# A change to a kernel

A Trainium2 kernel in Tile for eight cores. Each change is traced through the code before it is run; then its result is given, and at the end why.

## The inputs

From the reference program:

~~~python
D_MODEL = 1024
BATCH = 1
SEQ = 256
DEPTH = 2
N_A = DEPTH // 2
N_B = DEPTH - N_A
GLA_HEADS = 4
GLA_KD = D_MODEL // 2
GLA_VD = D_MODEL
GLA_DK = GLA_KD // GLA_HEADS
GLA_DV = GLA_VD // GLA_HEADS
GLA_RANK = 16
GLA_TAU = 16.0
GLA_CHUNK = 64
FOX_HEADS = 16
FOX_HEAD_DIM = 64
FOX_WIDTH = FOX_HEADS * FOX_HEAD_DIM
FOX_BLOCK = 128
D_FF = 2816
PLE_DIM = 256
LN_EPS = 1e-5
DEEPNORM_ALPHA = (2 * DEPTH) ** 0.25
DEEPNORM_BETA = (8 * DEPTH) ** -0.25
kernel_name = "yoco_gla_fox_macaron_deepnorm"
_drawn_inputs = setup_float32
def setup_float32(seed: int = 0) -> dict:
    key = jax.random.key(0)
    ks = jax.random.split(key, 32)
    f32 = jnp.float32
    def nrm(k, shape, fan_in, scale=1.0):
        return jax.random.normal(k, shape, f32) * (scale * fan_in ** -0.5)
    def gain(k, shape):
        return 1.0 + 0.02 * jax.random.normal(k, shape, f32)
    def bias(k, shape):
        return 0.02 * jax.random.normal(k, shape, f32)
    gla_in_width = 2 * GLA_KD + 2 * GLA_VD + GLA_RANK
    return {
        "x": jax.random.normal(ks[0], (BATCH, SEQ, D_MODEL), f32),
        "p": jax.random.normal(ks[1], (DEPTH, BATCH, SEQ, PLE_DIM), f32),
        "ffn1_w_in": nrm(ks[2], (DEPTH, D_MODEL, 2 * D_FF), D_MODEL),
        "ffn1_w_out": nrm(ks[3], (DEPTH, D_FF, D_MODEL), D_FF, DEEPNORM_BETA),
        "ln1_g": gain(ks[4], (DEPTH, D_MODEL)),
        "ln1_b": bias(ks[5], (DEPTH, D_MODEL)),
        "gla_w_in": nrm(ks[6], (N_A, D_MODEL, gla_in_width), D_MODEL),
        "gla_w_a2": nrm(ks[7], (N_A, GLA_RANK, GLA_KD), GLA_RANK),
        "gla_b_a": bias(ks[8], (N_A, GLA_KD)),
        "gla_gn_g": gain(ks[9], (N_A, GLA_VD)),
        "gla_gn_b": bias(ks[10], (N_A, GLA_VD)),
        "gla_w_o": nrm(ks[11], (N_A, GLA_VD, D_MODEL), GLA_VD, DEEPNORM_BETA),
        "fox_w_kvf": nrm(ks[12], (D_MODEL, 2 * FOX_WIDTH + FOX_HEADS), D_MODEL),
        "fox_b_f": 2.0 + 2.0 * jax.random.uniform(ks[13], (FOX_HEADS,), f32),
        "fox_w_in": nrm(ks[14], (N_B, D_MODEL, 2 * FOX_WIDTH), D_MODEL),
        "fox_w_o": nrm(ks[15], (N_B, FOX_WIDTH, D_MODEL), FOX_WIDTH, DEEPNORM_BETA),
        "ln2_g": gain(ks[16], (DEPTH, D_MODEL)),
        "ln2_b": bias(ks[17], (DEPTH, D_MODEL)),
        "ffn2_w_in": nrm(ks[18], (DEPTH, D_MODEL, 2 * D_FF), D_MODEL),
        "ffn2_w_out": nrm(ks[19], (DEPTH, D_FF, D_MODEL), D_FF, DEEPNORM_BETA),
        "ple_w_gate": nrm(ks[20], (DEPTH, D_MODEL, D_MODEL), D_MODEL),
        "ple_w_proj": nrm(ks[21], (DEPTH, PLE_DIM, D_MODEL), PLE_DIM, DEEPNORM_BETA),
        "ln3_g": gain(ks[22], (DEPTH, D_MODEL)),
        "ln3_b": bias(ks[23], (DEPTH, D_MODEL)),
    }
def setup_float32(seed=0):
    import zlib
    import numpy as np
    out = dict(_drawn_inputs(seed))
    spreads = {}
    factors = {'gla_w_a2': 2.913,
     'gla_b_a': 8.0,
     'gla_gn_g': 26.735,
     'gla_gn_b': 27.406,
     'fox_b_f': 30.576}
    for name, (base, spread) in spreads.items():
        noise = np.random.default_rng([zlib.crc32(name.encode()), seed]).standard_normal(out[name].shape)
        drawn = base * np.exp(spread * noise) if base else spread * noise
        out[name] = __import__('jax').numpy.asarray(drawn.astype(out[name].dtype))
    for name, factor in factors.items():
        out[name] = (out[name] * factor).astype(out[name].dtype)
    return out
def setup_inputs():
    return {k: jnp.asarray(v).astype(jnp.bfloat16) for k, v in setup_float32(0).items()}
~~~

## The kernel

This version passes the check below. Lines that stand in the diff are not repeated here, as marked.

~~~python
import heapq
from concourse import mybir
import concourse.bass as bass
from concourse.masks import make_identity, make_lower_triangular, make_upper_triangular
G = [list(range(8))]
AF = mybir.ActivationFunctionType
OP = mybir.AluOpType
BF = mybir.dt.bfloat16
F32 = mybir.dt.float32
I32 = mybir.dt.int32
CORES = ("core_a", "core_b", "hbm")
# ... lines 12 to 18 stand in the diff
        "ffn2_w_out": (None, CORES, None),
        "gla_w_o": (None, CORES, None),
        "fox_w_o": (None, CORES, None),
        "gla_gn_g": (None, CORES),
        "gla_gn_b": (None, CORES),
        "ple_w_gate": (None, None, CORES),
        "ple_w_proj": (None, None, CORES),
    }
class Kernel:
    def __init__(self, tc, ins, outs):
        self.tc, self.nc, self.ins, self.out = tc, tc.nc, ins, outs[0]
    def load(self, eng, out, in_):
        ins = eng.dma_start(out=out, in_=in_)
        lst = self.loads
        if eng is self.nc.sync and self.window and len(lst) >= self.window:
            self.tc.add_manual_dep(
                ins.ins, lst[-self.window].ins.name,
                mybir.DependencyInfo(mybir.DependencyClass.Sync, mybir.DependencyReason.DATA),
                reason="load window")
        if eng is self.nc.sync:
            lst.append(ins)
        return ins
    def load_ffn(self, name, l, w, wo):
        nc, ins = self.nc, self.ins
        src = ins[name + "_w_in"][l].rearrange("(p k) n -> p k n", p=128)
        for k in range(0, 8, 2):
            self.load(nc.sync, w[:, k:k + 2, 0, 0:352], src[:, k:k + 2, bass.ds(self.pS * 352, 352)])
            self.load(nc.sync, w[:, k:k + 2, 1, 0:352], src[:, k:k + 2, bass.ds(self.pS * 352 + 2816, 352)])
        so = ins[name + "_w_out"][l]
        for b in range(2):
            self.load(nc.sync, wo[:, b, :], so[b * 128:(b + 1) * 128, :])
        self.load(nc.sync, wo[0:96, 2, :], so[256:352, :])
    def build(self):
        tc, nc, ins = self.tc, self.nc, self.ins
        self.loads, self.window = [], 8
        with tc.sbuf_pool(name="const", bufs=1) as cp, tc.sbuf_pool(name="work", bufs=2) as wp, \
                tc.psum_pool(name="psum", bufs=1) as pp:
# ... lines 56 to 67 stand in the diff
            for i in range(3):
                for j, s in enumerate("gb"):
                    nc.scalar.dma_start(out=self.lnp[:, i, j, :, :], in_=ins[f"ln{i+1}_{s}"].rearrange("l (p k) -> p l k", p=128))
# ... lines 71 to 80 stand in the diff
            self.window = 4
            self.gq = T([128, 8, 128], BF, "gq")
            self.gk = T([128, 8, 128], BF, "gk")
            self.gr = T([128, 8, 128], BF, "gr")
            self.gv = T([128, 8, 256], BF, "gv")
            self.load(nc.sync, self.gr[:], gw[:, :, bass.ds(self.pS * 128 + 2048, 128)])
            self.load(nc.sync, self.gq[:], gw[:, :, bass.ds(hS * 128, 128)])
            self.load(nc.sync, self.gk[:], gw[:, :, bass.ds(hS * 128 + 512, 128)])
            for k in range(0, 8, 4):
                self.load(nc.sync, self.gv[:, k:k + 4], gw[:, k:k + 4, bass.ds(hS * 256 + 1024, 256)])
            self.gwo = T([128, 1024], BF, "gwo")
            self.load(nc.sync, self.gwo[:], ins["gla_w_o"][0])
            self.wgate = T([128, 2, 1024], BF, "wgate")
            self.wproj = T([128, 2, 256], BF, "wproj")
            self.p_sb = T([128, 2, 2, 256], BF, "p_sb")
            self.load(nc.sync, self.p_sb[:].rearrange("t l h n -> t (l h) n"), ins["p"].rearrange("l o (h t) n -> t (l o h) n", t=128))
            self.load(nc.sync, self.wproj[:], ins["ple_w_proj"].rearrange("l (p k) n -> p l (k n)", p=128))
            self.load(nc.sync, self.wgate[:, 0], ins["ple_w_gate"][0].rearrange("(p k) n -> p (k n)", p=128))
            self.load_ffn("ffn2", 0, self.ffw["20"], self.ffo["20"])
            fk = ins["fox_w_kvf"].rearrange("(p k) n -> p k n", p=128)
            fi = ins["fox_w_in"][0].rearrange("(p k) n -> p k n", p=128)
            self.fk = T([128, 8, 128], BF, "fk")
            self.fv = T([128, 8, 130], BF, "fv")
            self.fq = T([128, 8, 128], BF, "fq")
            self.fg = T([128, 8, 128], BF, "fg")
            self.fwo = T([128, 1024], BF, "fwo")
            self.bfr = T([128, 2], BF, "bfr")
            self.load(nc.sync, self.fv[:, :, 128:130], fk[:, :, bass.ds(self.pS * 2 + 2048, 2)])
            self.load(nc.sync, self.fv[:, :, 0:128], fk[:, :, bass.ds(self.pS * 128 + 1024, 128)])
            self.load(nc.sync, self.fk[:], fk[:, :, bass.ds(self.pS * 128, 128)])
            self.load(nc.sync, self.bfr[:], ins["fox_b_f"][bass.ds(self.pS * 2, 2)].unsqueeze(0).to_broadcast([128, 2]))
            self.load_ffn("ffn1", 1, self.ffw["11"], self.ffo["11"])
            self.load(nc.sync, self.fq[:], fi[:, :, bass.ds(self.pS * 128, 128)])
            self.load(nc.sync, self.fg[:], fi[:, :, bass.ds(self.pS * 128 + 1024, 128)])
            self.load(nc.sync, self.fwo[:], ins["fox_w_o"][0])
            self.load(nc.sync, self.wgate[:, 1], ins["ple_w_gate"][1].rearrange("(p k) n -> p (k n)", p=128))
# ... lines 117 to 122 stand in the diff
            identf = T([128, 128], F32, "identf")
            nc.vector.tensor_copy(identf[:], self.ident[:])
            hi = float(1.4140625)
# ... lines 126 to 131 stand in the diff
            nc.vector.tensor_tensor(self.selw[:], iv[:, 0:4, :], iv[:, 4:8, :], op=OP.add)
            nc.vector.tensor_tensor(self.selw[:, 0:2, :], self.selw[:, 0:2, :], self.selw[:, 2:4, :], op=OP.add)
# ... lines 134 to 139 stand in the diff
            nc.gpsimd.memset(self.tri[:], 1.0)
            nc.gpsimd.affine_select(out=self.tri[:, 0:128], in_=self.tri[:, 0:128], compare_op=OP.is_ge, fill=0.0,
                                    base=0, pattern=[[1, 128]], channel_multiplier=-1)
            self.neg = T([128, 128], BF, "neg")
            nc.gpsimd.memset(self.neg[:], 0.0)
            nc.gpsimd.affine_select(out=self.neg[:], in_=self.neg[:], compare_op=OP.is_ge, fill=NEG,
                                    base=0, pattern=[[-1, 128]], channel_multiplier=1)
            self.rmask = T([128, 128], F32, "rmask")
# ... lines 148 to 190 stand in the diff
        while q:
            t, i = heapq.heappop(q)
            try:
                dt = next(gens[i])
# ... lines 195 to 256 stand in the diff
        pT = self.sb([128, 2, 128], BF, "pT", h)
        tp = self.ps([128, 2, 128], BF, "ptp", "T")
# ... lines 259 to 265 stand in the diff
            nc.tensor.matmul(zp[:, 1, :], pT[:, kb, :], self.wproj[:, l, kb * 128:(kb + 1) * 128], start=(kb == 0), stop=(kb == 1))
        th = self.sb([128, 128], F32, "plth", h)
        nc.scalar.activation(th[:], zp[:, 0, :], AF.Tanh, scale=0.5)
        pl = self.sb([128, 128], BF, "pl", h)
        nc.vector.scalar_tensor_tensor(pl[:], th[:], 1.0, zp[:, 1, :], op0=OP.add, op1=OP.mult)
# ... lines 271 to 325 stand in the diff
        sem = cc.sems[(s * 2 + h) * 2 + 1]
        ev = self.ag[s][h]
        n = cc.remote_dma_broadcast_einops(ev[:], xn[:].rearrange("p t k -> p (t k)"), remote_sem=sem, repeat="R p f -> S p R f")
        cc.wait_inc(sem, n, acquire=[ev[:]])
# ... lines 330 to 515 stand in the diff
    Kernel(tc, ins, outs).build()
~~~

## The check

Each version is built for the chip and then run in the instruction-level simulator with its race detector on. The run must end, and the outputs must be finite and agree with the reference within bounds. A version can fail by a data race, a semaphore race, a deadlock, NaN or inf, wrong values, a read of memory that it has not written, or a refusal by the build. The simulator fills memory that was never written with NaN and refuses most reads of bytes that still belong to an earlier tile. Tile gives a tile its slot at its first write; tiles of one tag take their slots in the order in which the code first writes them, while other ready work may be reordered; a deadlock over slots is found when the kernel is built.

## Change 1, to the kernel above

~~~diff
--- before.py
+++ after.py
@@ -12,7 +12,8 @@
 ALPHA = 4.0 ** 0.25
 EPS = 1e-5
 NEG = -1.0e9
-MAN = False
+OFF = 5.5
+SETL, SETS = "natural_log_exp_and_others", "silu_and_others"
 def input_shard_spec():
     return {
         "ffn1_w_out": (None, CORES, None),
@@ -56,12 +57,12 @@
             self.cp, self.wp, self.pp = cp, wp, pp
             T = lambda shape, dt, name: cp.tile(shape, dt, name=name)
             self.pS = nc.sync.partition_id()
-            x_sb = [T([128, 1024], BF, f"x_sb{h}") for h in range(2)]
+            x_sb = [self.sb([128, 1024], BF, "part", h) for h in range(2)]
             for h in range(2):
                 nc.scalar.dma_start(out=x_sb[h][:], in_=ins["x"][0, h * 128:(h + 1) * 128, :])
             self.ffw, self.ffo = {}, {}
             for key in ("10", "20", "11", "21"):
-                self.ffw[key] = T([128, 8, 2, 384], BF, f"ffw{key}")
+                self.ffw[key] = T([128, 8, 2, 352], BF, f"ffw{key}")
                 self.ffo[key] = T([128, 3, 1024], BF, f"ffo{key}")
             self.load_ffn("ffn1", 0, self.ffw["10"], self.ffo["10"])
             self.lnp = T([128, 3, 2, 2, 8], BF, "lnp")
@@ -71,10 +72,11 @@
             gw = ins["gla_w_in"][0].rearrange("(p k) n -> p k n", p=128)
             self.wa = T([128, 8, 16], BF, "wa")
             self.load(nc.sync, self.wa[:], gw[:, :, 3072:3088])
-            self.wa2 = T([17, 128], BF, "wa2")
+            self.wa2 = T([16, 128], BF, "wa2")
+            self.ba = T([1, 128], BF, "ba")
             hS = self.pS // 2
             self.load(nc.sync, self.wa2[0:16, :], ins["gla_w_a2"][0][:, bass.ds(hS * 128, 128)])
-            self.load(nc.sync, self.wa2[16:17, :], ins["gla_b_a"][:, bass.ds(hS * 128, 128)])
+            self.load(nc.sync, self.ba[:], ins["gla_b_a"][:, bass.ds(hS * 128, 128)])
             self.gn = T([128, 2], BF, "gn")
             self.load(nc.sync, self.gn[:, 0:1], ins["gla_gn_g"].rearrange("o p -> p o"))
             self.load(nc.sync, self.gn[:, 1:2], ins["gla_gn_b"].rearrange("o p -> p o"))
@@ -117,6 +119,8 @@
             self.load_ffn("ffn2", 1, self.ffw["21"], self.ffo["21"])
             self.pV = nc.vector.partition_id()
             self.pT = nc.tensor.partition_id()
+            warm = T([128, 512], BF, "warm")
+            nc.vector.memset(warm[:], 0.0)
             self.ident = T([128, 128], BF, "ident")
             make_identity(nc, self.ident[:])
             self.ident2 = T([128, 3, 128], BF, "ident2")
@@ -126,6 +130,9 @@
             nc.vector.tensor_scalar(self.ident2[:, 0, :], identf[:], hi, None, op0=OP.mult)
             nc.vector.tensor_scalar(self.ident2[:, 1, :], identf[:], ALPHA - hi, None, op0=OP.mult)
             nc.vector.tensor_scalar(self.ident2[:, 2, :], identf[:], 0.5, None, op0=OP.mult)
+            self.own = T([128, 2, 128], BF, "own")
+            nc.vector.memset(self.own[:], 0.0)
+            nc.vector.tensor_copy(self.own[:, bass.ds(self.pV // 4, 1), :], self.ident2[:, 2:3, :])
             self.sel = T([128, 16], BF, "sel")
             self.selw = T([128, 4, 16], F32, "selw")
             iv = identf[:].rearrange("p (j t) -> p j t", t=16)
@@ -134,6 +141,10 @@
             nc.vector.tensor_tensor(self.sel[:], self.selw[:, 0, :], self.selw[:, 1, :], op=OP.add)
             self.ones = T([128, 128], BF, "ones")
             nc.vector.memset(self.ones[:], 1.0 / 1024.0)
+            self.one = T([1, 128], BF, "one")
+            nc.vector.memset(self.one[:], 1.0)
+            self.eps = T([128, 1], F32, "eps")
+            nc.vector.memset(self.eps[:], EPS)
             self.zeros = T([128, 64], BF, "zeros")
             nc.vector.memset(self.zeros[:], 0.0)
             self.tri = T([128, 256], BF, "tri")
@@ -148,43 +159,48 @@
             nc.gpsimd.memset(self.rmask[:], 1.0)
             nc.gpsimd.memset(self.rmask[:, 0:1], 0.0)
             nc.gpsimd.memset(self.rmask[:, 64:65], 0.0)
-            for key in ("10", "20", "11", "21"):
-                nc.gpsimd.memset(self.ffw[key][:, :, :, 352:384], 0.0)
+            self.jV = (self.pV % 2) * 128
+            self.lnf = T([128, 3, 2, 2, 8], F32, "lnf")
+            nc.vector.tensor_scalar(self.lnf[:, :, 0], self.lnp[:, :, 0], 0.375, None, op0=OP.mult)
+            nc.vector.tensor_copy(self.lnf[:, :, 1], self.lnp[:, :, 1])
             self.gnf = T([128, 2], F32, "gnf")
-            nc.gpsimd.tensor_copy(self.gnf[:], self.gn[:])
             self.bff = T([128, 2], F32, "bff")
-            nc.gpsimd.tensor_copy(self.bff[:], self.bfr[:])
-            self.jV = nc.vector.snap((self.pV % 2) * 128) if False else (self.pV % 2) * 128
-            self.lnf = T([128, 3, 2, 2, 8], F32, "lnf")
-            nc.gpsimd.tensor_copy(self.lnf[:], self.lnp[:])
             self.a2a = [[T([128, 1024], BF, f"a2a{s}_{h}") for h in range(2)] for s in range(6)]
             self.ag = [[T([128, 8, 128], BF, f"ag{s}_{h}") for h in range(2)] for s in range(6)]
             shared = [t[:] for s in range(6) for h in range(2) for t in (self.a2a[s][h], self.ag[s][h])]
             self.kT = T([128, 256], BF, "kT")
             self.vS = [T([128, 128], BF, f"vS{h}") for h in range(2)]
-            self.nl = [T([128, 2, 2], BF, f"nl{h}") for h in range(2)]
+            self.nl = T([128, 2, 2, 2], BF, "nl")
+            self.fl = T([128, 2, 2], F32, "fl")
             self.gstate = T([128, 256], BF, "gstate")
+            self.wz = T([128, 8, 128], BF, "wz")
+            self.stage = [0, 0]
+            E = mybir.EngineType
             with tc.collective(replica_groups=G, shared_outs=shared, sems=24) as cc:
                 self.cc = cc
-                self.x0 = []
-                self.xown = [None, None]
-                for h in range(2):
-                    x0 = T([128, 8, 128], BF, f"x0T{h}")
-                    for k4 in range(2):
-                        ps = pp.tile([128, 4, 128], BF, name="xtp", tag="gu", bufs=4)
-                        for k in range(4):
-                            nc.tensor.transpose(ps[:, k, :], x_sb[h][:, k4 * 4 + k::8], self.ident[:])
-                        if k4 == 0:
-                            nc.vector.tensor_copy(x0[:, 0:4, :], ps[:])
-                        else:
-                            nc.scalar.copy(x0[:, 4:8, :], ps[:])
-                    xo = T([128, 16, 8], BF, f"xown{h}")
-                    nc.vector.tensor_copy(xo[:].rearrange("p t k -> p k t"), x0[:, :, bass.ds(self.pV * 16, 16)])
-                    self.x0.append(x0)
-                    self.xown[h] = xo
-                self.xs = [(lambda k, h=h: self.x0[h][:, k, :]) for h in range(2)]
-                self.pTt = [[None, None], [None, None]]
-                self.merge([self.half(0), self.half(1)], [0.0, 0.01])
+                with tc.manual_schedule(engines={E.PE, E.Activation, E.DVE, E.Pool}):
+                    nc.scalar.preload_act_table_set(SETS)
+                    wps = self.ps([128, 512], F32, "warmp", "T")
+                    for i in range(7):
+                        nc.tensor.matmul(wps[:], warm[:, 0:128], warm[:], start=True, stop=True)
+                    self.x0 = []
+                    self.xown = [None, None]
+                    for h in range(2):
+                        x0 = T([128, 8, 128], BF, f"x0T{h}")
+                        for k4 in range(2):
+                            ps = self.ps([128, 4, 128], BF, "xtp", f"{'XZ'[k4]}{h}")
+                            for k in range(4):
+                                nc.tensor.transpose(ps[:, k, :], x_sb[h][:, k4 * 4 + k::8], self.ident[:])
+                            if k4 == 0:
+                                nc.vector.tensor_copy(x0[:, 0:4, :], ps[:])
+                            else:
+                                nc.scalar.copy(x0[:, 4:8, :], ps[:])
+                        xo = T([128, 16, 8], BF, f"xown{h}")
+                        nc.vector.tensor_copy(xo[:].rearrange("p t k -> p k t"), x0[:, :, bass.ds(self.pV * 16, 16)])
+                        self.x0.append(x0)
+                        self.xown[h] = xo
+                    self.xs = [(lambda k, h=h: self.x0[h][:, k, :]) for h in range(2)]
+                    self.merge([self.half(0), self.half(1), self.prep()], [0.0, OFF, 7.0])
     def merge(self, gens, starts):
         q = [(s, i) for i, s in enumerate(starts)]
         heapq.heapify(q)
@@ -195,62 +211,101 @@
                 heapq.heappush(q, (t + dt, i))
             except StopIteration:
                 pass
+    def prep(self):
+        nc = self.nc
+        nc.gpsimd.tensor_copy(self.gnf[:], self.gn[:])
+        nc.gpsimd.tensor_copy(self.bff[:], self.bfr[:])
+        tp = self.ps([16, 8, 128], BF, "wtp", "T")
+        for k in range(8):
+            nc.tensor.transpose(tp[:, k, :], self.wa[:, k, :], self.ident[:])
+        waT = self.sb([16, 8, 128], BF, "waT", 0)
+        nc.vector.tensor_copy(waT[:], tp[:])
+        yield 0.8
+        for z in range(2):
+            wp = self.ps([128, 4, 128], F32, "wzp", "T")
+            for k in range(4):
+                nc.tensor.matmul(wp[:, k, :], waT[:, z * 4 + k, :], self.wa2[0:16, :], start=True, stop=True)
+            nc.scalar.copy(self.wz[:, z * 4:z * 4 + 4, :], wp[:])
+            yield 0.8
     def half(self, h):
-        yield from self.ffn(h, "10")
+        yield from self.ffn(h, "10", first=True)
+        if h == 1:
+            self.nc.scalar.preload_act_table_set(SETL)
         yield from self.reduce_ln(h, 0, 0, 0)
         yield from self.gla(h)
+        if h == 1:
+            self.nc.scalar.preload_act_table_set(SETS)
         yield from self.reduce_ln(h, 1, 1, 0)
         yield from self.ffn(h, "20", ple=0)
         yield from self.reduce_ln(h, 2, 2, 0)
-        yield from self.kvf(h)
-        yield from self.ffn(h, "11")
+        yield from self.ffn(h, "11", kvf=True)
         yield from self.reduce_ln(h, 3, 0, 1)
         yield from self.fox(h)
+        if h == 1:
+            self.nc.scalar.preload_act_table_set(SETS)
         yield from self.reduce_ln(h, 4, 1, 1)
         yield from self.ffn(h, "21", ple=1)
         yield from self.reduce_ln(h, 5, 2, 1)
         yield from self.store(h)
     def ps(self, shape, dt, name, tag):
-        bufs = {"gu": 4, "Y": 1, "S": 1, "T": 1}[tag]
-        return self.pp.tile(shape, dt, name=name, tag=tag, bufs=bufs)
+        return self.pp.tile(shape, dt, name=name, tag=tag, bufs=1)
     def sb(self, shape, dt, name, h):
         return self.wp.tile(shape, dt, name=name, tag=name + f"_{h}", bufs=1)
-    def ffn(self, h, key, ple=None):
+    def ffn(self, h, key, ple=None, first=False, kvf=False):
         nc = self.nc
         w, wo, xs = self.ffw[key], self.ffo[key], self.xs[h]
-        g = self.ps([128, 3, 128], F32, "ffg", "gu")
-        u = self.ps([128, 3, 128], F32, "ffu", "gu")
-        for k in range(8):
+        sil, hT = [None] * 3, [None] * 3
+        M = (128, 128, 96)
+        sil = [self.sb([128, 128], F32, f"sil{b}", h) for b in range(3)]
+        hT = [self.sb([128, 128], BF, f"hT{b}", h) for b in range(3)]
+        def up(ps, j, b, k, start, stop):
+            c = slice(b * 128, b * 128 + M[b])
+            nc.tensor.matmul(ps[0:M[b], j, :], w[:, k, 0, c], xs(k), start=start, stop=False)
+            nc.tensor.matmul(ps[0:M[b], j + 1, :], w[:, k, 1, c], xs(k), start=False, stop=stop)
+        def act(ps, j, b):
+            m = M[b]
+            nc.scalar.activation(sil[b][0:m], ps[0:m, j, :], AF.Silu)
+            nc.vector.scalar_tensor_tensor(hT[b][0:m], sil[b][0:m], 0.5, ps[0:m, j + 1, :], op0=OP.mult, op1=OP.mult)
+        if first and h == 0:
+            X = self.ps([128, 4, 128], F32, "ffx", f"X{h}")
+            Z = self.ps([128, 2, 128], F32, "ffz", f"Z{h}")
+            for k in range(8):
+                up(Z, 0, 1, k, k == 0, k == 7)
+                for b in ((0, 2) if k < 7 else (2, 0)):
+                    up(X, b, b, k, k + b == 0, k == 7 and b == 0)
+                if k % 2:
+                    yield 1.0
+            act(Z, 0, 1)
+            act(X, 0, 0)
+            yield 0.6
+            act(X, 2, 2)
+            order = (1, 0, 2)
+        else:
             for b in range(3):
-                nc.tensor.matmul(g[:, b, :], w[:, k, 0, b * 128:(b + 1) * 128], xs(k), start=(k + b == 0), stop=(k + b == 9))
-                nc.tensor.matmul(u[:, b, :], w[:, k, 1, b * 128:(b + 1) * 128], xs(k), start=(k + b == 0), stop=(k + b == 9))
-            if k == 3:
-                yield 1.3
-        sil = self.sb([128, 3, 128], F32, "sil", h)
-        nc.scalar.activation(sil[:], g[:], AF.Silu)
-        hT = self.sb([128, 3, 128], BF, "hT", h)
-        nc.vector.scalar_tensor_tensor(hT[:], sil[:], 0.5, u[:], op0=OP.mult, op1=OP.mult)
-        yield 1.3
+                ps = self.ps([128, 2, 128], F32, "ffx", f"{'XZX'[b]}{h}")
+                for k in range(8):
+                    up(ps, 0, b, k, k == 0, k == 7)
+                act(ps, 0, b)
+                yield 0.9
+            order = (0, 1, 2)
         if ple is not None:
             pl = self.ple(h, ple)
-        Y = self.ps([128, 1024], F32, "Y", "Y")
-        def mm(n, b):
-            K = 128 if b < 2 else 96
-            nc.tensor.matmul(Y[:, n * 512:(n + 1) * 512], hT[0:K, b, :], wo[0:K, b, n * 512:(n + 1) * 512],
-                             start=(b == 0), stop=(b == 2))
-        if ple is None:
+            yield 0.3
+        if kvf:
+            self.kvf_f(h)
+        Y = [self.ps([128, 512], F32, f"Y{n}", f"Y{n}") for n in range(2)]
+        for i, b in enumerate(order):
+            if i == 2 and ple is not None:
+                for n in range(2):
+                    nc.tensor.matmul(Y[n][:, bass.ds((self.pT % 4) * 128, 128)], self.own[:, n, :], pl[:], start=False, stop=False)
             for n in range(2):
-                for b in range(3):
-                    mm(n, b)
-        else:
-            for n in range(2):
-                mm(n, 0)
-                mm(n, 1)
-            nc.tensor.matmul(Y[:, bass.ds(self.pT * 128, 128)], self.ident2[:, 2, :], pl[:], start=False, stop=False)
-            mm(0, 2)
-            mm(1, 2)
-        self.evac_send(h, Y)
-        yield 3.5
+                nc.tensor.matmul(Y[n][:], hT[b][0:M[b]], wo[0:M[b], b, n * 512:(n + 1) * 512], start=(i == 0), stop=(i == 2))
+            yield 0.45
+        if kvf and h == 1:
+            nc.scalar.preload_act_table_set(SETL)
+        yield from self.evac_send(h, Y)
+        if kvf:
+            self.kvf(h)
     def ple(self, h, l):
         nc = self.nc
         xs = self.xs[h]
@@ -259,7 +314,7 @@
         for kb in range(2):
             nc.tensor.transpose(tp[:, kb, :], self.p_sb[:, l, h, kb::2], self.ident[:])
         nc.vector.tensor_copy(pT[:], tp[:])
-        zp = self.ps([128, 2, 128], F32, "zp", "gu")
+        zp = self.ps([128, 2, 128], F32, "zp", "T")
         for k in range(8):
             nc.tensor.matmul(zp[:, 0, :], xs(k), self.wgate[:, l, k * 128:(k + 1) * 128], start=(k == 0), stop=(k == 7))
         for kb in range(2):
@@ -271,55 +326,56 @@
         return pl
     def evac_send(self, h, Y):
         nc, cc = self.nc, self.cc
-        s = self.stage[h] if hasattr(self, "stage") else None
-        if not hasattr(self, "stage"):
-            self.stage = [0, 0]
-            s = 0
+        s = self.stage[h]
         part = self.sb([128, 1024], BF, f"part", h)
-        nc.vector.tensor_copy(part[:, 0:512], Y[:, 0:512])
-        nc.scalar.copy(part[:, 512:1024], Y[:, 512:1024])
+        nc.vector.tensor_copy(part[:, 0:512], Y[0][:])
+        nc.scalar.copy(part[:, 512:1024], Y[1][:])
         sem = cc.sems[(s * 2 + h) * 2]
         recv = self.a2a[s][h]
         n = cc.remote_dma_broadcast_einops(recv[:], part[:], remote_sem=sem, rearrange="R (S t) f -> S (R t) f")
         cc.wait_inc(sem, n, acquire=[recv[:]])
-    def rsqrt(self, v, n, name, h):
-        nc = self.nc
-        y = self.sb([128, n], F32, name + "y", h)
-        t = self.sb([128, n], F32, name + "t", h)
-        nc.vector.tensor_scalar(y[:].bitcast(I32), v.bitcast(I32), -0.5, 1597463007.0, op0=OP.mult, op1=OP.add)
-        for _ in range(3):
-            nc.vector.tensor_tensor(t[:], y[:], y[:], op=OP.mult)
-            nc.vector.scalar_tensor_tensor(t[:], t[:], -0.5, v, op0=OP.mult, op1=OP.mult)
-            nc.vector.scalar_tensor_tensor(y[:], t[:], 1.5, y[:], op0=OP.add, op1=OP.mult)
-        return y
+        yield 0.6
     def reduce_ln(self, h, s, i, l):
         nc, cc = self.nc, self.cc
         recv = self.a2a[s][h]
-        S = self.ps([128, 128], F32, "lnS", "S")
+        S = self.ps([128, 160], F32, "lnS", "S")
         xo = self.xown[h][:].rearrange("p t k -> p (t k)")
-        nc.tensor.matmul(S[:], self.ident2[:, 0, :], xo, start=True, stop=False)
-        nc.tensor.matmul(S[:], self.ident2[:, 1, :], xo, start=False, stop=False)
-        for k in range(8):
-            nc.tensor.matmul(S[:, k::8], recv[:, k::8], self.sel[:], start=False, stop=(k == 7))
+        nc.tensor.matmul(S[:, 0:128], self.ident2[:, 0, :], xo, start=True, stop=False)
+        nc.tensor.matmul(S[:, 0:128], self.ident2[:, 1, :], xo, start=False, stop=False)
+        yield 1.4
+        for k in range(8):
+            nc.tensor.matmul(S[:, k:128:8], recv[:, k::8], self.sel[:], start=False, stop=(k == 7))
+        yield 0.3
         rr = self.sb([128, 2, 128], BF, "rr", h)
-        nc.vector.tensor_copy(rr[:, 0, :], S[:])
-        nc.scalar.activation(rr[:, 1, :], S[:], AF.Square)
-        st = self.ps([128, 2, 16], F32, "lnst", "T")
-        for k in range(8):
-            nc.tensor.matmul(st[:], self.ones[:], rr[:, :, k::8], start=(k == 0), stop=(k == 7))
-        mv = self.sb([128, 2, 16], F32, "mv", h)
-        nc.vector.tensor_copy(mv[:], st[:])
-        v = self.sb([128, 16], F32, "lnv", h)
-        nc.vector.tensor_tensor(v[:], mv[:, 0, :], mv[:, 0, :], op=OP.mult)
-        nc.vector.tensor_tensor(v[:], mv[:, 1, :], v[:], op=OP.subtract)
-        nc.vector.tensor_scalar(v[:], v[:], 0.0, EPS, op0=OP.max, op1=OP.add)
-        y = self.rsqrt(v[:], 16, "lnr", h)
-        d = self.sb([128, 16, 8], F32, "lnd", h)
+        nc.vector.tensor_copy(rr[:, 0, :], S[:, 0:128])
+        nc.vector.tensor_tensor(rr[:, 1, :], S[:, 0:128], rr[:, 0, :], op=OP.mult)
+        yield 0.5
+        st = S[:, 128:160].rearrange("p (a t) -> p a t", a=2)
+        for k in range(8):
+            nc.tensor.matmul(st, self.ones[:], rr[:, :, k::8], start=(k == 0), stop=(k == 7))
+        yield 0.4
         bc = lambda a: a.unsqueeze(2).to_broadcast([128, 16, 8])
         bk = lambda a: a.unsqueeze(1).to_broadcast([128, 16, 8])
-        nc.vector.tensor_tensor(d[:], S[:].rearrange("p (t k) -> p t k", k=8), bc(mv[:, 0, :]), op=OP.subtract)
-        nc.vector.tensor_tensor(d[:], d[:], bc(y[:]), op=OP.mult)
-        nc.vector.tensor_tensor(d[:], d[:], bk(self.lnf[:, i, 0, l, :]), op=OP.mult)
+        q = self.sb([128, 6, 16], F32, "lnq", h)
+        t0, v, y0, t, w, p = (q[:, j, :] for j in range(6))
+        y = self.sb([128, 16], F32, "lny", h)
+        d = self.sb([128, 16, 8], F32, "lnd", h)
+        dg = self.sb([128, 16, 8], F32, "lndg", h)
+        mu = self.sb([128, 16], F32, "lnmu", h)
+        nc.vector.tensor_copy(mu[:], st[:, 0])
+        nc.vector.tensor_tensor(t0, mu[:], mu[:], op=OP.mult)
+        nc.vector.scalar_tensor_tensor(v, st[:, 1], EPS, t0, op0=OP.add, op1=OP.subtract)
+        nc.vector.tensor_tensor(d[:], S[:, 0:128].rearrange("p (t k) -> p t k", k=8), bc(mu[:]), op=OP.subtract)
+        yield 0.5
+        nc.vector.tensor_scalar(y0.bitcast(I32), v.bitcast(I32), -0.5, 1597463007.0, op0=OP.mult, op1=OP.add)
+        nc.vector.tensor_tensor(t, y0, y0, op=OP.mult)
+        nc.vector.tensor_tensor(dg[:], d[:], bk(self.lnf[:, i, 0, l, :]), op=OP.mult)
+        nc.vector.tensor_tensor(w, t, v, op=OP.mult)
+        yield 0.6
+        nc.vector.scalar_tensor_tensor(p, w, -10.0 / 3.0, w, op0=OP.add, op1=OP.mult)
+        nc.vector.scalar_tensor_tensor(y[:], p, 5.0, y0, op0=OP.add, op1=OP.mult)
+        yield 0.4
+        nc.vector.tensor_tensor(d[:], dg[:], bc(y[:]), op=OP.mult)
         xn = self.cp.tile([128, 16, 8], BF, name=f"xn{s}_{h}")
         nc.vector.tensor_tensor(xn[:], d[:], bk(self.lnf[:, i, 1, l, :]), op=OP.add)
         self.xown[h] = xn
@@ -330,186 +386,217 @@
         evf = ev[:].rearrange("p r f -> p (r f)")
         self.xs[h] = lambda k: evf[:, k::8]
         self.stage[h] = s + 1
-        yield 4.0
-    def logsig(self, out, src, shape, h, name):
+        yield 0.6 + 1.4
+    def softplus_na(self, src, shape, h, name):
         nc = self.nc
         a = self.sb(shape, F32, name + "a", h)
         nc.scalar.activation(a[:], src, AF.Abs)
         nc.scalar.activation(a[:], a[:], AF.Exp, scale=-1.0)
         nc.scalar.activation(a[:], a[:], AF.Ln, bias=1.0)
-        nc.vector.scalar_tensor_tensor(out, src, 0.0, a[:], op0=OP.min, op1=OP.subtract)
+        return a
     def gla(self, h):
         nc, xs = self.nc, self.xs[h]
-        ap = self.ps([16, 128], F32, "alr", "T")
-        for k in range(8):
-            nc.tensor.matmul(ap[:], self.wa[:, k, :], xs(k), start=(k == 0), stop=(k == 7))
-        alr = self.sb([17, 128], BF, "alrs", h)
-        nc.vector.memset(alr[:], 1.0)
-        nc.vector.tensor_copy(alr[0:16, :], ap[:])
-        zr = self.ps([128, 2, 128], F32, "zr", "gu")
-        for k in range(8):
-            nc.tensor.matmul(zr[:, 1, :], self.gr[:, k, :], xs(k), start=(k == 0), stop=(k == 7))
-        nc.tensor.matmul(zr[:, 0, :], self.wa2[:], alr[:], start=True, stop=True)
-        nc.scalar.preload_act_table_set("natural_log_exp_and_others")
+        X, Z, TT = f"X{h}", f"Z{h}", "T"
+        zr = self.ps([128, 2, 128], F32, "zr", X)
+        nc.tensor.matmul(zr[:, 0, :], self.ba[:], self.one[:], start=True, stop=False)
+        for k in range(8):
+            nc.tensor.matmul(zr[:, 0, :], self.wz[:, k, :], xs(k), start=False, stop=False)
+        for k in range(8):
+            nc.tensor.matmul(zr[:, 1, :], self.gr[:, k, :], xs(k), start=False, stop=(k == 7))
+        yield 0.95
         la = self.sb([128, 2, 128], F32, "la", h)
-        self.logsig(la[:], zr[:], [128, 2, 128], h, "gl")
-        qk = self.ps([128, 2, 128], F32, "gqk", "gu")
-        for k in range(8):
-            nc.tensor.matmul(qk[:, 0, :], self.gq[:, k, :], xs(k), start=(k == 0), stop=(k == 7))
-        for k in range(8):
-            nc.tensor.matmul(qk[:, 1, :], self.gk[:, k, :], xs(k), start=(k == 0), stop=(k == 7))
-        vp = self.ps([128, 256], F32, "gvp", "gu")
-        for k in range(8):
-            nc.tensor.matmul(vp[:], xs(k), self.gv[:, k, :], start=(k == 0), stop=(k == 7))
-        v = self.sb([128, 256], BF, "gv", h)
-        nc.vector.tensor_copy(v[:], vp[:])
-        yield 2.5
+        a = self.softplus_na(zr[:], [128, 2, 128], h, "gl")
+        qkv = self.ps([128, 4, 128], F32, "gqk", Z)
+        qk, vp = qkv[:, 0:2, :], qkv[:, 2:4, :].rearrange("p a b -> p (a b)")
+        for k in range(8):
+            nc.tensor.matmul(qk[:, 0, :], self.gq[:, k, :], xs(k), start=(k == 0), stop=False)
+        for k in range(8):
+            nc.tensor.matmul(qk[:, 1, :], self.gk[:, k, :], xs(k), start=False, stop=(k == 7))
+        yield 0.9
+        for k in range(8):
+            nc.tensor.matmul(vp, xs(k), self.gv[:, k, :], start=(k == 0), stop=(k == 7))
+        nc.vector.scalar_tensor_tensor(la[:], zr[:], 0.0, a[:], op0=OP.min, op1=OP.subtract)
+        yield 0.4
         c = self.sb([128, 128], F32, "gc", h)
         nc.vector.tensor_tensor_scan(c[:], self.rmask[:], la[:, 0, :], 0.0, op0=OP.mult, op1=OP.add)
-        E = self.sb([128, 3, 128], F32, "gE", h)
+        sg = self.sb([128, 128], F32, "gsg", h)
+        nc.scalar.activation(sg[:], la[:, 1, :], AF.Exp)
+        yield 0.4
+        E = [self.sb([128, 128], F32, f"gE{j}", h) for j in range(3)]
         l16 = self.sb([128, 2], F32, "gl16", h)
         nc.vector.tensor_scalar(l16[:], c[:, 63::64], 1.0 / 16, None, op0=OP.mult)
-        nc.scalar.activation(E[:, 0, :], c[:], AF.Exp, scale=1.0 / 16)
-        nc.scalar.activation(E[:, 1, :], c[:], AF.Exp, scale=-1.0 / 16)
+        v = self.sb([128, 256], BF, "gv", h)
+        nc.vector.tensor_copy(v[:], vp)
+        nc.scalar.activation(E[0][:], c[:], AF.Exp, scale=1.0 / 16)
+        nc.scalar.activation(E[1][:], c[:], AF.Exp, scale=-1.0 / 16)
+        yield 0.45
         nchunk = 2 if h == 0 else 1
         for j in range(nchunk):
-            nc.scalar.activation(E[:, 2, j * 64:(j + 1) * 64], c[:, j * 64:(j + 1) * 64], AF.Exp, bias=l16[:, j:j + 1], scale=-1.0 / 16)
-        sg = self.sb([128, 128], F32, "gsg", h)
-        nc.scalar.activation(sg[:], la[:, 1, :], AF.Exp)
+            nc.scalar.activation(E[2][:, j * 64:(j + 1) * 64], c[:, j * 64:(j + 1) * 64], AF.Exp, bias=l16[:, j:j + 1], scale=-1.0 / 16)
         qd = self.sb([128, 128], BF, "gqd", h)
         ki = self.sb([128, 128], BF, "gki", h)
         ks = self.sb([128, 128], BF, "gks", h)
-        nc.vector.scalar_tensor_tensor(qd[:], qk[:, 0, :], 128.0 ** -0.5, E[:, 0, :], op0=OP.mult, op1=OP.mult)
-        nc.vector.tensor_tensor(ki[:], qk[:, 1, :], E[:, 1, :], op=OP.mult)
+        nc.vector.scalar_tensor_tensor(qd[:], qk[:, 0, :], 128.0 ** -0.5, E[0][:], op0=OP.mult, op1=OP.mult)
+        nc.vector.tensor_tensor(ki[:], qk[:, 1, :], E[1][:], op=OP.mult)
+        yield 0.4
         W = 64 * nchunk
-        nc.vector.tensor_tensor(ks[:, 0:W], qk[:, 1, 0:W], E[:, 2, 0:W], op=OP.mult)
-        at = self.ps([128, 128], F32, "gat", "T")
+        nc.vector.tensor_tensor(ks[:, 0:W], qk[:, 1, 0:W], E[2][:, 0:W], op=OP.mult)
+        sr = self.sb([128, 2, 128], F32, "gsr", h)
+        nc.vector.tensor_tensor(sr[:, 0, :], zr[:, 1, :], sg[:], op=OP.mult)
+        at = self.ps([128, 128], F32, "gat", TT)
         nc.tensor.matmul(at[64:128, 0:64], self.zeros[:], qd[:, 0:64], start=True, stop=True)
         nc.tensor.matmul(at[0:64, 0:64], ki[:, 0:64], qd[:, 0:64], start=True, stop=True)
+        nc.tensor.matmul(at[64:128, 64:128], ki[:, 64:128], qd[:, 64:128], start=True, stop=True)
         nc.tensor.matmul(at[0:64, 64:128], ks[:, 0:64], qd[:, 64:128], start=True, stop=True)
-        nc.tensor.matmul(at[64:128, 64:128], ki[:, 64:128], qd[:, 64:128], start=True, stop=True)
+        yield 0.35
         aT = self.sb([128, 128], BF, "gaT", h)
         nc.vector.tensor_tensor(aT[:], at[:], self.tri[:, 0:128], op=OP.mult)
-        sr = self.sb([128, 128], F32, "gsr", h)
-        nc.vector.tensor_tensor(sr[:], zr[:, 1, :], sg[:], op=OP.mult)
-        o = self.ps([128, 256], F32, "go", "gu")
         if h == 1:
             q3 = self.sb([128, 64], BF, "gq3", h)
-            nc.vector.tensor_scalar(q3[:], qd[:, 64:128], E[:, 0, 63:64], None, op0=OP.mult)
+            nc.vector.tensor_scalar(q3[:], qd[:, 64:128], E[0][:, 63:64], None, op0=OP.mult)
+        nc.vector.tensor_scalar(sr[:, 1, :], sr[:, 0, :], self.gnf[:, 1:2], None, op0=OP.mult)
+        nc.vector.tensor_scalar(sr[:, 0, :], sr[:, 0, :], self.gnf[:, 0:1], None, op0=OP.mult)
+        yield 0.3
+        o = self.ps([128, 256], F32, "go", X)
         nc.tensor.matmul(o[:], aT[:], v[:], start=True, stop=(h == 0))
         if h == 1:
             nc.tensor.matmul(o[0:64, :], qd[:, 0:64], self.gstate[:], start=False, stop=True)
             nc.tensor.matmul(o[64:128, :], q3[:], self.gstate[:], start=False, stop=True)
+        yield 0.35
         bs = self.sb([128, 6], F32, "gbs", h)
         nc.vector.bn_stats(bs[:], o[:])
         mv = self.sb([128, 2], F32, "gmv", h)
         nc.vector.bn_aggr(mv[:], bs[:])
-        ve = self.sb([128, 1], F32, "gve", h)
-        nc.vector.tensor_scalar(ve[:], mv[:, 1:2], EPS, None, op0=OP.add)
-        y = self.rsqrt(ve[:], 1, "gnr", h)
+        yield 0.6
+        y = self.sb([128, 1], F32, "gny", h)
+        nc.scalar.activation(y[:], mv[:, 1:2], AF.Ln, bias=self.eps[:])
+        nc.scalar.activation(y[:], y[:], AF.Exp, scale=-0.5)
+        yield 0.6
         on = self.sb([128, 128], BF, "gon", h)
         nc.vector.tensor_scalar(on[:], o[:, bass.ds(self.jV, 128)], mv[:, 0:1], y[:], op0=OP.subtract, op1=OP.mult)
-        tp = self.ps([128, 128], BF, "gtp", "T")
+        yield 0.3
+        tp = self.ps([128, 128], BF, "gtp", TT)
         nc.tensor.transpose(tp[:], on[:], self.ident[:])
+        yield 0.2
         t1 = self.sb([128, 128], F32, "gt1", h)
-        nc.vector.tensor_scalar(t1[:], tp[:], self.gnf[:, 0:1], self.gnf[:, 1:2], op0=OP.mult, op1=OP.add)
+        nc.vector.tensor_tensor(t1[:], tp[:], sr[:, 0, :], op=OP.mult)
         og = self.sb([128, 128], BF, "gog", h)
-        nc.vector.tensor_tensor(og[:], t1[:], sr[:], op=OP.mult)
-        Y = self.ps([128, 1024], F32, "Y", "Y")
+        nc.vector.tensor_tensor(og[:], t1[:], sr[:, 1, :], op=OP.add)
+        yield 0.55
+        Y = [self.ps([128, 512], F32, f"Y{n}", f"Y{n}") for n in range(2)]
         for n in range(2):
-            nc.tensor.matmul(Y[:, n * 512:(n + 1) * 512], og[:], self.gwo[:, n * 512:(n + 1) * 512], start=True, stop=True)
-        self.evac_send(h, Y)
+            nc.tensor.matmul(Y[n][:], og[:], self.gwo[:, n * 512:(n + 1) * 512], start=True, stop=True)
+        yield 0.45
+        yield from self.evac_send(h, Y)
         if h == 0:
             kst = self.sb([128, 128], BF, "gkst", h)
-            nc.vector.tensor_scalar(kst[:, 0:64], ks[:, 0:64], E[:, 0, 127:128], None, op0=OP.mult)
+            nc.vector.tensor_scalar(kst[:, 0:64], ks[:, 0:64], E[0][:, 127:128], None, op0=OP.mult)
             nc.vector.tensor_copy(kst[:, 64:128], ks[:, 64:128])
-            tk = self.ps([128, 128], BF, "gtk", "T")
+            tk = self.ps([128, 128], BF, "gtk", TT)
             nc.tensor.transpose(tk[:], kst[:], self.ident[:])
             kT = self.sb([128, 128], BF, "gkT", h)
             nc.vector.tensor_copy(kT[:], tk[:])
-            gs = self.ps([128, 256], F32, "gs", "gu")
+            gs = self.ps([128, 256], F32, "gs", Z)
             nc.tensor.matmul(gs[:], kT[:], v[:], start=True, stop=True)
             nc.vector.tensor_copy(self.gstate[:], gs[:])
-        yield 6.0
+    def kvf_f(self, h):
+        nc, xs = self.nc, self.xs[h]
+        fp = self.ps([128, 2], F32, "ffp", "T")
+        for k in range(8):
+            nc.tensor.matmul(fp[:], xs(k), self.fv[:, k, 128:130], start=(k == 0), stop=(k == 7))
+        nc.vector.tensor_tensor(self.fl[:, h, :], fp[:], self.bff[:], op=OP.add)
     def kvf(self, h):
         nc, xs = self.nc, self.xs[h]
-        kv = self.ps([128, 258], F32, "fkv", "gu")
-        for k in range(8):
-            nc.tensor.matmul(kv[:, 128:258], xs(k), self.fv[:, k, :], start=(k == 0), stop=(k == 7))
-        for k in range(8):
-            nc.tensor.matmul(kv[:, 0:128], self.fk[:, k, :], xs(k), start=(k == 0), stop=(k == 7))
-        nc.vector.tensor_copy(self.vS[h][:], kv[:, 128:256])
-        nc.vector.tensor_copy(self.kT[:, h * 128:(h + 1) * 128], kv[:, 0:128])
-        fl = self.sb([128, 2], F32, "fl", h)
-        nc.vector.tensor_tensor(fl[:], kv[:, 256:258], self.bff[:], op=OP.add)
-        lf = self.sb([128, 2], F32, "lf", h)
-        nc.scalar.preload_act_table_set("natural_log_exp_and_others")
-        self.logsig(lf[:], fl[:], [128, 2], h, "fl_")
-        nc.vector.tensor_scalar(self.nl[h][:, :, 0], lf[:], -1.0, None, op0=OP.mult)
-        nc.vector.scalar_tensor_tensor(self.nl[h][:, :, 1], lf[:], -1.0, self.nl[h][:, :, 0], op0=OP.mult, op1=OP.subtract)
-        yield 1.0
+        if h == 1:
+            a = self.softplus_na(self.fl[:], [128, 2, 2], h, "fl_")
+            lf = self.sb([128, 2, 2], F32, "lf", h)
+            nc.vector.scalar_tensor_tensor(lf[:], self.fl[:], 0.0, a[:], op0=OP.min, op1=OP.subtract)
+            nc.vector.tensor_scalar(self.nl[:, :, :, 0], lf[:], -1.0, None, op0=OP.mult)
+            nc.vector.scalar_tensor_tensor(self.nl[:, :, :, 1], lf[:], -1.0, self.nl[:, :, :, 0], op0=OP.mult, op1=OP.subtract)
+        kv = self.ps([128, 256], F32, "fkv", f"Z{h}")
+        for k in range(8):
+            nc.tensor.matmul(kv[:, 128:256], xs(k), self.fv[:, k, 0:128], start=(k == 0), stop=False)
+        for k in range(8):
+            nc.tensor.matmul(kv[:, 0:128], self.fk[:, k, :], xs(k), start=False, stop=(k == 7))
+        nc.scalar.copy(self.vS[h][:], kv[:, 128:256])
+        nc.scalar.copy(self.kT[:, h * 128:(h + 1) * 128], kv[:, 0:128])
     def fox(self, h):
         nc, xs = self.nc, self.xs[h]
         nk = 128 * (h + 1)
-        qg = self.ps([128, 2, 128], F32, "fqg", "gu")
+        nl = self.nl
+        qg = self.ps([128, 2, 128], F32, "fqg", "T")
         for k in range(8):
             nc.tensor.matmul(qg[:, 0, :], self.fq[:, k, :], xs(k), start=(k == 0), stop=(k == 7))
         qT = self.sb([128, 128], BF, "fqT", h)
         nc.vector.tensor_scalar(qT[:], qg[:, 0, :], 0.125, None, op0=OP.mult)
-        Ls = [self.ps([128, 256], F32, f"fL{e}", "gu") for e in range(2)]
+        Ls = [self.ps([128, 256], F32, f"fL{e}", f"{'XZ'[e]}{h}") for e in range(2)]
+        kw = dict(start=False, stop=False)
         for e in range(2):
             L = Ls[e]
-            kw = dict(start=False, stop=False)
-            nc.tensor.matmul(L[:, 0:nk], self.nl[0][:, e, 0:1].to_broadcast([128, 128]), self.tri[:, 0:nk], start=True, stop=False)
-            nc.tensor.matmul(L[:, 0:nk], self.nl[0][:, e, 1:2].to_broadcast([128, 128]), self.tri[:, 0:nk], **kw)
+            nc.tensor.matmul(L[:, 0:nk], nl[:, 0, e, 0:1].to_broadcast([128, 128]), self.tri[:, 0:nk], start=True, stop=False)
+            nc.tensor.matmul(L[:, 0:nk], nl[:, 0, e, 1:2].to_broadcast([128, 128]), self.tri[:, 0:nk], **kw)
             if h == 1:
                 for z in range(2):
-                    nc.tensor.matmul(L[:, 128:256], self.nl[1][:, e, z:z + 1].to_broadcast([128, 128]), self.tri[:, 0:128], **kw)
+                    nc.tensor.matmul(L[:, 128:256], nl[:, 1, e, z:z + 1].to_broadcast([128, 128]), self.tri[:, 0:128], **kw)
             nc.tensor.matmul(L[:, nk - 128:nk], self.ident[:], self.neg[:], **kw)
-            nc.tensor.matmul(L[:, 0:nk], qT[e * 64:(e + 1) * 64, :], self.kT[e * 64:(e + 1) * 64, 0:nk], start=False, stop=True)
+        for e in range(2):
+            nc.tensor.matmul(Ls[e][:, 0:nk], qT[e * 64:(e + 1) * 64, :], self.kT[e * 64:(e + 1) * 64, 0:nk], start=False, stop=True)
+        yield 1.3
         for k in range(8):
             nc.tensor.matmul(qg[:, 1, :], self.fg[:, k, :], xs(k), start=(k == 0), stop=(k == 7))
-        th = self.sb([128, 128], F32, "fth", h)
-        nc.scalar.activation(th[:], qg[:, 1, :], AF.Tanh, scale=0.5)
-        yield 1.5
         nm = self.sb([128, 2], F32, "fnm", h)
         for e in range(2):
             nc.vector.tensor_reduce(nm[:, e:e + 1], Ls[e][:, 0:nk], axis=mybir.AxisListType.X, op=OP.max, negate=True)
-        P = self.sb([128, 2, 256], BF, "fP", h)
-        rs = self.sb([128, 2], F32, "frs", h)
+        yield 0.4
+        P = [self.sb([128, 256], BF, f"fP{e}", h) for e in range(2)]
+        rs = [self.sb([128, 1], F32, f"frs{e}", h) for e in range(2)]
+        rc = [self.sb([128, 1], F32, f"frc{e}", h) for e in range(2)]
+        Pn = [self.sb([128, 256], BF, f"fPn{e}", h) for e in range(2)]
         for e in range(2):
-            nc.scalar.activation(P[:, e, 0:nk], Ls[e][:, 0:nk], AF.Exp, bias=nm[:, e:e + 1], accum_out=rs[:, e:e + 1])
-        rc = self.sb([128, 2], F32, "frc", h)
-        nc.vector.reciprocal(rc[:], rs[:])
-        Pn = self.sb([128, 2, 256], BF, "fPn", h)
+            nc.scalar.activation(P[e][:, 0:nk], Ls[e][:, 0:nk], AF.Exp, bias=nm[:, e:e + 1], accum_out=rs[e][:])
+        yield 0.6
         for e in range(2):
-            nc.vector.tensor_scalar(Pn[:, e, 0:nk], P[:, e, 0:nk], rc[:, e:e + 1], 0.5, op0=OP.mult, op1=OP.mult)
+            nc.vector.reciprocal(rc[e][:], rs[e][:])
+            nc.vector.tensor_scalar(Pn[e][:, 0:nk], P[e][:, 0:nk], rc[e][:], None, op0=OP.mult)
+        yield 0.4
         nb = nk // 128
-        tp = self.ps([128, 2, nb, 128], BF, "ftp", "gu")
+        tp = self.ps([128, 2, nb, 128], BF, "ftp", f"X{h}")
         PT = self.sb([128, 2, nb, 128], BF, "fPT", h)
         for e in range(2):
             for b in range(nb):
-                nc.tensor.transpose(tp[:, e, b, :], Pn[:, e, b * 128:(b + 1) * 128], self.ident[:])
+                nc.tensor.transpose(tp[:, e, b, :], Pn[e][:, b * 128:(b + 1) * 128], self.ident[:])
         nc.vector.tensor_copy(PT[:], tp[:])
-        oT = self.ps([128, 128], F32, "foT", "T")
+        a = self.softplus_na(qg[:, 1, :], [128, 128], h, "fg_")
+        lg = self.sb([128, 128], F32, "flg", h)
+        nc.vector.scalar_tensor_tensor(lg[:], qg[:, 1, :], 0.0, a[:], op0=OP.min, op1=OP.subtract)
+        sg = self.sb([128, 128], F32, "fsg", h)
+        nc.scalar.activation(sg[:], lg[:], AF.Exp)
+        yield 0.6
+        oT = self.ps([128, 128], F32, "foT", f"Z{h}")
         for e in range(2):
             for b in range(nb):
                 nc.tensor.matmul(oT[e * 64:(e + 1) * 64, :], self.vS[b][:, e * 64:(e + 1) * 64], PT[:, e, b, :], start=(b == 0), stop=(b == nb - 1))
+        yield 0.3
         og = self.sb([128, 128], BF, "fog", h)
-        nc.vector.scalar_tensor_tensor(og[:], th[:], 1.0, oT[:], op0=OP.add, op1=OP.mult)
-        Y = self.ps([128, 1024], F32, "Y", "Y")
+        nc.vector.tensor_tensor(og[:], sg[:], oT[:], op=OP.mult)
+        yield 0.35
+        Y = [self.ps([128, 512], F32, f"Y{n}", f"Y{n}") for n in range(2)]
         for n in range(2):
-            nc.tensor.matmul(Y[:, n * 512:(n + 1) * 512], og[:], self.fwo[:, n * 512:(n + 1) * 512], start=True, stop=True)
-        self.evac_send(h, Y)
-        yield 5.0
+            nc.tensor.matmul(Y[n][:], og[:], self.fwo[:, n * 512:(n + 1) * 512], start=True, stop=True)
+        yield 0.45
+        yield from self.evac_send(h, Y)
     def store(self, h):
         nc, xs = self.nc, self.xs[h]
-        ps = self.ps([128, 8, 128], BF, "stp", "S")
-        for k in range(8):
-            nc.tensor.transpose(ps[:, k, :], xs(k), self.ident[:])
         o = self.sb([128, 128, 8], BF, "part", h)
-        nc.vector.tensor_copy(o[:, 0:64, :], ps[:, :, 0:64].rearrange("t k p -> t p k"))
-        nc.scalar.copy(o[:, 64:128, :], ps[:, :, 64:128].rearrange("t k p -> t p k"))
+        for z in range(2):
+            ps = self.ps([128, 4, 128], BF, "stp", f"{'XZ'[z]}{h}")
+            for k in range(4):
+                nc.tensor.transpose(ps[:, k, :], xs(z * 4 + k), self.ident[:])
+            dst = o[:, :, z * 4:z * 4 + 4].rearrange("t p k -> t k p")
+            if z == 0:
+                nc.vector.tensor_copy(dst, ps[:])
+            else:
+                nc.scalar.copy(dst, ps[:])
         nc.sync.dma_start(out=self.out[0, h * 128:(h + 1) * 128, :], in_=o[:].rearrange("t p k -> t (p k)"))
         yield 1.0
 def kernel(tc, ins, outs):
~~~

### Trace

1. Hunks in order.
- Constants: `OFF = 5.5`, table-set names. `x_sb` moves to tags `part_0`/`part_1`. `ffw` shrinks from 384 to 352 columns.
- `wa2` becomes [16,128], and a new `ba` [1,128] holds the bias.
- New tiles: `warm`, `own`, `one`, `eps`, `nl` (merged), `fl`, `wz`. `lnf` gains a scaled 0.375 half.
- The body moves into `tc.manual_schedule` for PE, Activation, DVE and Pool. `merge` now runs three generators with starts `[0.0, OFF, 7.0]`.
- `prep` is new. `ps` uses `bufs=1` per tag: X0, Z0, X1, Z1, Y0, Y1, S, T.
- `ffn`, `evac_send`, `reduce_ln`, `gla`, `kvf`, `fox` and `store` are cut into many yielded segments, with changed tiles.

2. PSUM space. Eight tags of one buffer each. The largest tiles are [128,512] F32 and [128,4,128] F32, 2048 bytes per partition, one bank. The two BF `T` tiles [16,8,128] and [128,2,128] fit as well. Eight banks of eight: it fits exactly.

3. SBUF. Each `ffw` tile loses 8·2·32·2 = 1024 bytes per partition, four in all, and `x_sb` now shares `part`. Additions such as `wz` (2048 bytes), `warm` (1024) and `own` (512) are small. The complete total is not formed here; growth is small. Does `x_sb` in `part` collide with the later `part`? The first `part` write waits for the transposes of `x_sb[h]`, which precede `merge`. Closed.

4. `prep` values. `wtp` takes `wa[:, k, :]` [128,16] to [16,128]; `wzp` computes `waT.T @ wa2`, [128,128] per k. So `wz` is wa·wa2, and `zr[:, 0]` sums `wz[:, k].T @ xs(k)` on the bias seeded by `ba` and `one`. Correct algebra. In `zr`, only the `ba` matmul has `start=True`; `zr[:, 1]` begins on cleared bits and overwrites, as the Trainium skill's page on PSUM states for disjoint columns.

5. LayerNorm. With w = v·y0², `(w - 10/3)·w + 5` times 0.375 is (15 − 10w + 3w²)/8, a higher-order correction to the inverse root. The 0.375 sits in `lnf[:, :, 0]`. `st` shares the S bank and starts after S's groups have ended: the skill says `first_mm` clears bits, not data, so the later read of `S[:, 0:128]` holds. Closed.

6. Code order now comes from `merge`: pop the smallest (t, i), run one segment, push t+dt. Half 0 by hand:
- `ffn("10", first)`: four yields of 1.0, then 0.6, three of 0.45, `evac_send` 0.6. Total 6.55.
- `reduce_ln`: 1.4, 0.3, 0.5, 0.4, 0.5, 0.6, 0.4 and `0.6 + 1.4`. Total 6.1. Half 0 enters `gla` at 12.65.

Half 1 starts at 5.5 and takes the else branch, since `first and h == 0` is false: three of 0.9, three of 0.45, 0.6. Total 4.65, so `reduce_ln` starts at 10.15 and `gla` at 16.25. The gap between the halves is 3.60.

7. Shared tags under those times. Does S overlap? Half 0 holds it from 6.55 to 9.15, half 1 from 10.15 to 12.75; later the gap stays 3.60 against a hold of 2.6. Y: half 0 from 4.6 to 5.95, half 1 from 8.2 to 9.55; in `gla` 19.4–19.85 and 23.0–23.45. T: `prep` uses it from 7.0 to 8.6, each tile read in its own segment; half 0's `gat` 16.15–16.5, its `gtp` 18.65–18.85; half 1's `gat` 19.75–20.1. In `fox`, `qg` holds T from entry for 2.7, shorter than 3.60, and half 1 is in `reduce_ln` meanwhile. No slot cycle.

8. What passes between the halves? `gstate` is written by half 0 and read by half 1:
- half 0, after `yield from self.evac_send(h, Y)`: `nc.vector.tensor_copy(self.gstate[:], gs[:])`.
- half 1: `nc.tensor.matmul(o[0:64, :], qd[:, 0:64], self.gstate[:], start=False, stop=True)`.

Is the write traced first? Yields of `gla` before the `o` segment: 0.95, 0.9, 0.4, 0.4, 0.45, 0.4, 0.35, 0.3, sum 4.15. From there to the `gs` segment: 0.35 (o), 0.6 (bn), 0.6 (Ln/Exp), 0.3 (on), 0.2 (tp), 0.55 (og), 0.45 (Y), 0.6 (evac), sum 3.65.

Half 0 writes `gstate` in the segment at 12.65 + 4.15 + 3.65 = 20.45. Half 1 reads it in the segment at 16.25 + 4.15 = 20.40. The read segment is popped first. The needed gap is 3.65 and the real one is 3.60.

9. Check of step 8. The difference of 0.05 is far above float rounding. `prep` pushes its own entries and does not shift the halves. The `half` function adds only `preload_act_table_set` for h = 1, without a yield. The `ffn` branch taken by half 1 has neither ple nor kvf. Does another line write `gstate` earlier? `self.gstate = T([128, 256], BF, "gstate")` only declares it; the only printed write is the copy above, and no memset of it is printed. `gla` runs once per half. So the matmul is recorded before any writer, no read-after-write edge can be made, and PE order is kept under the manual schedule. The copy becomes a later overwrite.

10. The other cross-half data. Half 0 reaches `fox` at 48.35 and half 1's `kvf`, which writes the whole of `nl`, runs at 45.85: in order. `vS[0]` and `kT` of half 0 are written at 42.25, before half 1's use. `gnf` and `bff` are written at 7.0, ahead of `gla`. `wz` is complete at 8.6, before 12.65. Table sets: SETL at 10.15 before half 0's first Exp at 13.6; SETS at 24.05 before its Silu at 26.55. Closed.

11. Weighing. The certain fault is half 1's read of `gstate` with nothing written into it, decided by the merge times on every run. Stale NaN reaching `o` would be the consequence; the read itself comes first. A builder complaint over a tile that has no slot yet is possible, but its form is not in the printed lines. Forecast: the version fails by a read of never-written memory.

Verdict before the run: it reads memory that it has not written, or goes out of bounds (chance of passing: 6 in 100).

### Result

The version read memory that it had not written, or went out of bounds.

~~~text
concourse.bass_interp.WorkerFailure: Worker process crashed during simulation: 1 (exit code 1), 2 (exit code 1), 3 (exit code 1), 4 (exit code 1), 5 (exit code 1), 6 (exit code 1), 7 (exit code 1), 8 (exit code 1)
Worker 1 raised RuntimeError: Attempt to read data for sbuf tensor gstate_287 (id: 81) accessed memory that's uninitialized
(The other workers' errors are in this exception's `raised`, and on stderr.)
~~~

## Trying a fix

Step 8 found this fault: the `gstate_287` of the message is the `gstate` that half 1 reads at 20.40, before the write at 20.45. A repair has to trace the copy first; `OFF = 5.7` raises the gap from 3.60 to 3.80, above the needed 3.65.

~~~diff
--- before.py
+++ after.py
@@ -13,5 +13,5 @@
 EPS = 1e-5
 NEG = -1.0e9
-OFF = 5.5
+OFF = 5.7
 SETL, SETS = "natural_log_exp_and_others", "silu_and_others"
 def input_shard_spec():
~~~

Half 1 now reads `gstate` at 20.60, after the write at 20.45. Its `gat` holds T until 20.30, before half 0's `gtk` takes it at 20.45; a gap above 3.95 would cross them. S needs 2.6 and `fqg` 2.7, both below 3.80, and `kvf` of half 1 at 46.05 still precedes 48.35. No space changes. A numerical or accumulation-group fault hidden until now remains the main risk. Chance of passing: 82 in 100.

The patched version passed the check.

The run confirms that the larger offset cures the fault, though not how hunks act alone; the patched version was not run on a chip. The forecast's "a gap above 3.95 would cross them" holds only up to 4.30, where `gat` is traced after `gtk`. Another place to mend is the block from `kst` to `self.gstate`, traced beside the `gla` `Y` matmuls, before `yield 0.45`; that would put the write at 19.40, but it was not run.

## Why change 1 failed

The rule comes from the code. `merge` pops the smallest time and thereby fixes the order in which instructions are traced. A read traced before its only write has nothing to wait for.

In the passing kernel the `gs` copy and the `o` matmuls stood in one segment of `gla`, between `yield 2.5` and `yield 6.0`, so a lag of 0.01 sufficed. By the code a chip would also multiply by stale SBUF (not run).

The trace in hindsight. Step 8 decided it, and recounting the yields gives the same numbers. Step 9's claim of a single printed write holds in the code.

Step 2 is false in "The two BF `T` tiles": four BF tiles carry that tag, `wtp`, `ptp`, `gtp` and `gtk`. All fit one bank, so its bank count stands. Step 1 is false that `evac_send`, `kvf` and `store` are cut into many yielded segments: `evac_send` gains one yield, `kvf` loses its only one and now runs inside `ffn`, and `store` keeps its single `yield 1.0`. The times in steps 6 to 10 follow the code all the same.

Step 7 leaves `ptp`, `zp`, `ffp` and `gtk` out of its list for T. The first three are each written and read within one segment, at times when the other half holds no T tile. `gtk` is traced at 20.45, after half 1's `gat` is released at 20.10, so the conclusion stands; in the patched version that release moves to 20.30, still before it.

The result settles the doubt in step 11: the build accepted the tile, and the simulator refused the read. Step 3 left the SBUF total unformed; this build got past allocation.

To carry over. When a hand-merged schedule gets new yields or start offsets, add up the yields on both sides of every tile passed between the generators, and check that the writing segment is popped before the reading one.
